# A change to a kernel

A Trainium2 kernel in raw Bass. Each change is traced through the code before it is run; then its result is given, and at the end why.

## The inputs

From the reference program:

~~~python
D_MODEL = 1024
BATCH = 1
SEQ = 256
DEPTH = 2
N_MIXERS = 2
RET_QK_DIM = 256
RET_HEADS = D_MODEL // RET_QK_DIM
RET_V_DIM = 2 * RET_QK_DIM
RET_QK = RET_HEADS * RET_QK_DIM
RET_V = RET_HEADS * RET_V_DIM
RET_CHUNK = 128
ROPE_BASE = 10000.0
DILATED_PAIRS = ((128, 1), (512, 4), (2048, 16))
ATT_GROUPS = 3
ATT_HEAD_DIM = 64
ATT_HEADS = D_MODEL // ATT_HEAD_DIM
ATT_GROUP_W = ATT_HEADS * ATT_HEAD_DIM
BAND_BLOCK = 128
NUM_BUCKETS = 32
MAX_DISTANCE = 2048
D_FF = ((8 * D_MODEL + 3 * 256 - 1) // (3 * 256)) * 256
DEEPNORM_ALPHA = (2 * DEPTH) ** 0.25
DEEPNORM_BETA = (8 * DEPTH) ** -0.25
LN_EPS = 1e-5
GN_EPS = 1e-5
GRID_W = 64
CTX_LEN = 256
N_EVEN = (DEPTH + 1) // 2
N_ODD = DEPTH // 2
C_HYENA = D_MODEL // 2
C_NA = D_MODEL - C_HYENA
NA_HEAD_DIM = 32
NA_HEADS = C_NA // NA_HEAD_DIM
NA_WIN_R = 8
NA_WIN_C = 16
NA_QB = 16
NA_BAND = NA_QB + NA_WIN_C
HYENA_ORDER = 2
HYENA_SHORT = 3
HYENA_EMB = 33
HYENA_BANDS = (HYENA_EMB - 1) // 2
HYENA_FILTER_HID = 64
def setup_inputs(seed=0):
    out = dict(first_inputs(seed))
    for name, value in second_inputs(seed + 1).items():
        if name != "x":
            out[name + "_2"] = value
    return out
def setup_inputs(seed=0):
    import zlib
    import numpy as np
    out = dict(_drawn_inputs(seed))
    spreads = {}
    factors = {'rel_bias': 2.976,
     'hy_f_b1_2': 2.698,
     'hy_f_b2_2': 2.713,
     'hy_f_freq_2': 8.0,
     'na_rpb_2': 2.863,
     'b_router_2': 2.837,
     'final_g_2': 8.535,
     'hy_short_b_2': 2.808}
    for name, (base, spread) in spreads.items():
        noise = np.random.default_rng([zlib.crc32(name.encode()), seed]).standard_normal(out[name].shape)
        drawn = base * np.exp(spread * noise) if base else spread * noise
        out[name] = __import__('jax').numpy.asarray(drawn.astype(out[name].dtype))
    for name, factor in factors.items():
        out[name] = (out[name] * factor).astype(out[name].dtype)
    return out
~~~

## The kernel

This version passes the check below. Parts that the changes do not touch are left out, as marked.

~~~python
from contextlib import ExitStack
import numpy as np
import concourse.bass as bass
from concourse import mybir
F32 = mybir.dt.float32
ALU = mybir.AluOpType
ACT = mybir.ActivationFunctionType
AX_X = mybir.AxisListType.X
P = 128
T = 256
TT = T // P
D = 1024
KD = D // P
# ... lines 14 to 18 left out
ITEMS = 12
SLOT = 2048
BANK = 512
NEG = -1.0e30
RH, RDK, RDV = 4, 256, 512
AG, AH, AHD = 3, 16, 64
BUCKETS, MAX_DIST = 32, 2048
ROWS_W = 384
DILATIONS = ((128, 1), (512, 4), (2048, 16))
HC = 512
NH, NHD = 16, 32
# ... lines 30 to 63 left out
class At:
    def __init__(self, i=None, e=None):
        self.i, self.e = i, e
    def plus(self, value, per_i, per_e=0):
        if self.i is not None:
            value = value + self.i * per_i
        if self.e is not None:
            value = value + self.e * per_e
        return value
HERE = At()
class Signal:
    def __init__(self, sem, stages, credits=0):
        self.sem = sem
        self.base = {}
        total = credits
        for name, count in stages:
            self.base[name] = total
# ... lines 81 to 86 stand in the diff
        def sb(name, shape, dt=F32):
            return ctx.enter_context(nc.sbuf_tensor(name, shape, dt))
        def sem(name):
            return ctx.enter_context(nc.semaphore(name))
        FR = mybir.dt.float32r
        raw3 = sb("raw3", [P, RING, SLOT])
        w_hi = sb("w_hi", [P, SPLIT, HALF], FR)
        w_lo = sb("w_lo", [P, SPLIT, HALF], FR)
        x_hi = sb("x_hi", [P, KD, T], FR)
        x_lo = sb("x_lo", [P, KD, T], FR)
        h_hi = sb("h_hi", [P, KD, T], FR)
        h_lo = sb("h_lo", [P, KD, T], FR)
        x_tok = sb("x_tok", [P, TT, D])
        work = sb("work", [P, TT, D])
        hid = sb("hid", [P, 2304])
# ... lines 102 to 113 left out
        router_lo = sb("router_lo", [P, KD, EXPERTS], FR)
        route = sb("route", [P, TT, 4, EXPERTS])
        over = sb("over", [P, 4, EXPERTS])
        item_pos = sb("item_pos", [P, TT, ITEMS])
        item_gate = sb("item_gate", [P, TT, ITEMS])
        table_f = sb("table_f", [P, ITEMS])
        table = sb("table", [P, ITEMS], mybir.dt.int32)
        pairs = sb("pairs", [P, 2, EXPERTS, EXPERTS])
# ... lines 122 to 127 stand in the diff
        def carve(at, *shape):
            n = int(np.prod(shape))
            assert at + n <= BIG
            v = big[:, at:at + n]
            if len(shape) == 1:
                return v
            names = "abcd"[:len(shape)]
            kw = {k: s for k, s in zip(names[1:], shape[1:])}
            return v.rearrange(f"p ({' '.join(names)}) -> p {' '.join(names)}", **kw)
# ... lines 137 to 145 left out
        r_tmp = carve(19200, 2, T)
        r_y = carve(0, TT, RH * RDV)
        ada_raw = carve(8192, ADA_SLOTS, SLOT)
# ... lines 149 to 160 stand in the diff
        b_rows = carve(1024, ROWS_W)
        y_k = carve(0, 2, 2, 2, HC)
        y_dft = carve(4096, 4, 2, T)
# ... lines 164 to 206 left out
        split_free = sem("split_free")
# ... lines 208 to 212 left out
        bias_in = [sem(f"bias_in{i}") for i in range(2)]
# ... lines 214 to 233 left out
        PROJ = [("ret_in", 24), ("att_in", 36), ("w_in", 16), ("four_a", 8), ("four_y", 4)]
        proj_saved = Signal(sem("proj_saved"), PROJ, credits=6)
# ... lines 236 to 238 left out
        silu_done = Signal(sem("silu_done"), GLU, credits=1)
        h_ready = Signal(sem("h_ready"), GLU)
        h_turned = Signal(sem("h_turned"), GLU)
        h_high = Signal(sem("h_high"), GLU)
        h_cut = Signal(sem("h_cut"), GLU, credits=1)
# ... lines 244 to 260 left out
        HEADS = [("att", 2 * AH), ("nat", 2 * NH)]
        scored = Signal(sem("scored"), HEADS)
        negmax = Signal(sem("negmax"), HEADS)
        probs = Signal(sem("probs"), HEADS)
        probs_t = Signal(sem("probs_t"), HEADS)
# ... lines 266 to 271 stand in the diff
        router_cut = sem("router_cut")
        selg_ready = sem("selg_ready")
        conv_f, conv_y, conv_t, conv_out = sem("conv_f"), sem("conv_y"), sem("conv_t"), sem("conv_out")
# ... lines 275 to 278 left out
        def used(stage, n):
            return SPLIT + 2 * (FIRST_BLOCK[stage] + n) + 2
        block = ctx.enter_context(nc.Block())
        @block.sync
        def _(sp):
            def load(stage, n, src, at=HERE):
                b = FIRST_BLOCK[stage] + n
                if b < RING:
                    pass
                elif b < FIRST_BLOCK["moe"]:
                    sp.wait_ge(split_ready, at.plus(2 * (b - RING) + 2, 12))
                elif n < RING_E and at.e is None:
                    sp.wait_ge(split_ready, 2 * (b - n))
                    if n == 0:
                        sp.wait_ge(x_ready.sem, x_ready.after("m2", 1))
                else:
                    sp.wait_ge(split_ready, at.plus(2 * (b - RING_E) + 2, 12, 84))
                k = src.shape[1]
                sp.dma_start(raw(SLOT_OF[b]).rearrange("p (k w) -> p k w", k=k), src
                             ).then_inc(landed[SLOT_OF[b]], 16)
            def wide(w, c0, half):
                return w.rearrange("(k p) n -> p k n", p=P)[:, 4 * half:4 * half + 4, bass.ds(c0, 512)]
            def narrow(w, c0):
                return w.rearrange("(k p) n -> p k n", p=P)[:, :, bass.ds(c0, 256)]
# ... lines 303 to 329 left out
            for b in range(12):
                if b >= ADA_SLOTS:
                    sp.wait_ge(ada_used, b - ADA_SLOTS + 1)
# ... lines 333 to 337 left out
            for b in range(16):
                load("ret_in", 8 + b, wide(a["ret_w_in"], 2048 + (b // 2) * 512, b % 2))
            for b in range(8):
                load("ret_out", b, down(a["ret_w_out"], 2 * b))
            def ffn(stage, layer):
                up = a["ffn_w_up"][layer, :, :]
                dn = a["ffn_w_down"][layer, :, :]
                load_glu(stage, 5, (narrow(up, 2560), narrow(up, FFN + 2560), down(dn, 20)),
# ... lines 346 to 357 stand in the diff
            for b in range(10):
                load("w_in", b, narrow(a["w_in_2"], b * 256))
            for b in range(2):
                load("w_in", 10 + b, wide(a["w_in_2"], 2560, b))
            for b in range(4):
                load("mix_out", b, down(a["w_mix_out_2"], 2 * b))
            load_glu("ffn2", 5, (narrow(a["ffn_w1_2"], 2560), narrow(a["ffn_w3_2"], 2560), down(a["ffn_w2_2"], 20)),
                     lambda j, half: wide(a["ffn_w1_2"], j * 512, half),
# ... lines 366 to 377 left out
            sp.wait_ge(table_ready, 1)
# ... lines 379 to 382 left out
            for b in range(AHEAD):
                sp.wait_ge(split_ready, count * 84 + (2 * (FIRST_BLOCK["moe"] + b - RING_E) + 2))
                sp.dma_start(raw(b).rearrange("p (k w) -> p k w", k=4), w1[:, 0:4, 0:512]).then_inc(landed[b], 16)
# ... lines 386 to 390 left out
        def _(pool):
# ... lines 392 to 401 left out
            def link(ins):
                steps[0] += 1
                ins.then_inc(ada_step, 1)
                pool.wait_ge(ada_step, steps[0])
# ... lines 406 to 433 left out
            def load_gate(hl, used_by):
# ... lines 435 to 437 left out
                bias = a["b_ada_2"][hl // 2, (hl % 2) * 3072 + 2048:(hl % 2) * 3072 + 3072]
                pool.dma_start(ln_gb[:, 1, :], bias.partition_broadcast(P)).then_inc(ln_in, 16)
# ... lines 440 to 450 left out
            pool.dma_start(b_mask[0:AG * AH, :], a["rel_mask"]).then_inc(aux["bias_consts"], 16)
            pool.wait_ge(ada_ready, 1)
            modulation(1)
            pool.wait_ge(rows_saved, 1)
            pool.dma_start(rows_dram, b_rows[0:AG * AH, :]).then_inc(aux["rows_out"], 16)
            load_ln(2)
# ... lines 457 to 463 stand in the diff
            load_ln(3)
            save_gate(0)
            save_gate(1)
            pool.wait_ge(fm_saved.sem, fm_saved.after("att", 3))
# ... lines 468 to 481 left out
            for h in range(NH):
                if h >= 2:
                    pool.wait_ge(scored.sem, scored.after("nat", 2 * (h - 2) + 1))
                for r in range(2):
                    at = h * 15 * 31 + (WIN_R - 4 + r) * 31 + WIN_C - GRID_W
                    pool.dma_start(n_bias[64 * r:64 * r + 64, h % 2, :].rearrange("p (r c) -> p r c", c=GRID_W),
                                   bass.AP(a["na_rpb_2"].tensor, at, [[1, GRID_W], [31, 6], [1, GRID_W]])
                                   ).then_inc(bias_in[h % 2], 16)
                if h == 0:
                    pool.wait_ge(aux["n_mask"], 16)
                pool.wait_ge(bias_in[h % 2], 16 * (AH // 2) + 32 * (h // 2 + 1))
# ... lines 493 to 504 left out
        def _(pe):
            mm = nc.tensor.matmul
# ... lines 507 to 510 left out
            def cut_block(stage, n, at=HERE):
                return [[v.rearrange("p (k w) -> p k w", k=4) for v in half_block(stage, n, h, at)] for h in range(2)]
            def mm3(dst, lhs, rhs, start, stop):
                mm(dst, lhs[0], rhs[0], start=start, stop=False)
                mm(dst, lhs[0], rhs[1], start=False, stop=False)
                return mm(dst, lhs[1], rhs[0], start=False, stop=stop)
            def x_tile(k, t):
                return x_hi[:, k, t * P:(t + 1) * P], x_lo[:, k, t * P:(t + 1) * P]
            def x_all(k):
                return x_hi[:, k, :], x_lo[:, k, :]
            def column_tile(w, k, cols):
                return w[k // 4][0][:, k % 4, cols], w[k // 4][1][:, k % 4, cols]
# ... lines 523 to 532 left out
            def project_wide(stage, n, g, tiles, free=True, at=HERE):
                base = PROJ_BASE[stage]
                for t in range(len(tiles)):
                    pe.wait_ge(proj_saved.sem, at.plus(base + g + t + 1, 6))
                for q in range(4):
                    hi, lo = (v.rearrange("p (k w) -> p k w", k=2) for v in half_block(stage, n + q // 2, q % 2, at))
                    for t, tile in enumerate(tiles):
                        for k in range(2):
                            kk = 2 * q + k
                            last = mm3(ps[:, 2 + (base + g + t) % 6, :], tile(kk), (hi[:, k, :], lo[:, k, :]),
                                       kk == 0, kk == KD - 1)
                    last.then_inc(split_free, 1)
            def accumulate(stage, n, lhs, k0, start, stop, at=HERE, tiles=TT):
                for k in range(2):
                    hi, lo = half_block(stage, n, k, at)
# ... lines 548 to 555 left out
            def glu(stage, units, odd, tiles, lhs, at=HERE, per_item=0, after_second=None,
# ... lines 557 to 559 left out
                def columns(n, q0, bank, at):
                    for q in (q0, q0 + 1):
                        hi, lo = (v.rearrange("p (k w) -> p k w", k=2) for v in half_block(stage, n, q % 2, at))
# ... lines 563 to 662 left out
            tok_tiles = [lambda k, t=t: x_tile(k, t) for t in range(TT)]
# ... lines 664 to 666 left out
            for h in range(RH):
# ... lines 668 to 677 left out
                for t in range(TT):
                    bank = 1 + (2 * h + t) % 4
# ... lines 680 to 691 left out
            for part in range(2):
                transposes(f"ret{part}", r_y[:, :, part * D:(part + 1) * D], KD, first_bank=4)
                pe.wait_ge(fm_saved.sem, fm_saved.after(f"ret{part}", 3))
                for b in range(4 * part, 4 * part + 4):
                    accumulate("ret_out", b, x_tile, 2 * (b % 4), b == 0, b == 7)
            def first_block_ffn(xa, stage):
# ... lines 698 to 700 left out
                glu(stage, 5, True, TT, x_tile)
# ... lines 702 to 705 left out
            mm(ps[0:AG * AH, 7, 0:ROWS_W], b_tab[0:BUCKETS, 0:AG * AH], b_hot[0:BUCKETS, :],
               start=True, stop=True).then_inc(rows_ready, 1)
            transposes("x2", x_tok, KD)
# ... lines 709 to 728 stand in the diff
                    if h:
                        pe.wait_ge(probs.sem, probs.after(stage, u - 2))
                    scores(h, it).then_inc(scored.sem, 1)
                score(0, 0)
                score(0, 1)
                for h in range(nh):
                    for it in range(2):
                        u = 2 * h + it
                        pe.wait_ge(probs.sem, probs.after(stage, u))
                        if h:
                            pe.wait_ge(probs_fm.sem, probs_fm.after(stage, u - 2))
                        for q in range(n_tr[it]):
                            last = nc.tensor.transpose(psf[:, pt_bank[it] * BANK + q * P:pt_bank[it] * BANK + (q + 1) * P],
                                                       probs_of(it)[:, q * P:(q + 1) * P], ident)
                        last.then_inc(probs_t.sem, 1)
                        if h + 1 < nh:
                            score(h + 1, it)
                    for it in range(2):
                        u = 2 * h + it
                        pe.wait_ge(probs_fm.sem, probs_fm.after(stage, u))
                        if h:
# ... lines 750 to 777 stand in the diff
            for b in range(4):
                accumulate("att_out", b, x_tile, 2 * b, b == 0, b == 3)
            first_block_ffn("x3", "ffn1")
# ... lines 781 to 784 left out
            mm(ps[0:HID, 0, 0:T], y_w12[0:EMB, 0, :], y_feat[0:EMB, :], start=True, stop=True).then_inc(hy_pe, 1)
            pe.wait_ge(hy_act, 1)
            mm(ps[0:HID, 1, 0:T], y_w12[0:HID, 1, :], y_arg[0:HID, 2, :], start=True, stop=True).then_inc(hy_pe, 1)
# ... lines 788 to 800 left out
            for o in range(2):
                pe.wait_ge(hy_dve, 13 + o)
                for part in range(2):
                    for f in range(2):
                        bank = 4 * (o % 2) + 2 * part + f
# ... lines 806 to 818 left out
            g0 = PROJ_BASE["w_in"]
            g = g0
            for b in range(10):
# ... lines 822 to 826 left out
                for f in range(2):
                    wf = [column_tile(w, k, slice(f * P, (f + 1) * P)) for k in range(KD)]
                    dst = ps[:, 2 + (g + f) % 6, 0:T] if wide_k else ps[:, 2 + g % 6, f * T:(f + 1) * T]
# ... lines 830 to 946 left out
            def scatter(nth):
                pe.wait_ge(yc_ready, nth + 1)
                for t in range(TT):
                    for half in range(2):
                        bank = (2, 3, 5, 7)[2 * t + half]
# ... lines 952 to 973 left out
        def _(act):
            steps = [0]
            def link(ins):
                steps[0] += 1
                ins.then_inc(act_step, 1)
                act.wait_ge(act_step, steps[0])
            def ahead(stage, n, at=HERE):
                b = FIRST_BLOCK[stage] + n + AHEAD
                act.wait_ge(landed[SLOT_OF[b]],
                            at.plus(LANDING[b], 32 if b < FIRST_BLOCK["moe"] else 16, 112))
                for h in range(2):
                    m = 2 * (b) + h
# ... lines 986 to 995 stand in the diff
                    act.wait_ge(modulated.sem, modulated.after(stage, q))
                    nc.scalar.activation(hi[:, 2 * q:2 * q + 2, :], mod_tmp[:, 2 * q:2 * q + 2, :], ACT.Copy
                                         ).then_inc(fm_hi.sem, 1)
# ... lines 999 to 1009 left out
            def glu(stage, units, odd, tiles, at=HERE, per_item=0, before_last=None):
                def high(u, at, width=4):
                    act.wait_ge(h_turned.sem, at.plus(h_turned.after(stage, u), 1, per_item))
                    src = psf[:, 6 * BANK:6 * BANK + width * tiles * P].rearrange("p (f t) -> p f t", f=width)
                    nc.scalar.activation(h_hi[:, 0:width, 0:tiles * P], src, ACT.Copy).then_inc(h_high.sem, 1)
                def silu(u, n, at, width=512):
                    act.wait_ge(split_free, at.plus(used(stage, n), 12, 84))
# ... lines 1017 to 1049 left out
            g0 = PROJ_BASE["ret_in"]
            for b in range(8):
                ahead("ret_in", b)
                act.wait_ge(split_free, used("ret_in", b))
                nc.scalar.activation(r_raw[:, b, :, :].rearrange("p f t -> p (f t)"), ps[:, 2 + (g0 + b) % 6, :],
                                     ACT.Copy).then_inc(proj_saved.sem, 1)
            for nb in range(8):
                ahead("ret_in", 8 + 2 * nb)
                ahead("ret_in", 9 + 2 * nb)
                act.wait_ge(split_free, used("ret_in", 8 + 2 * nb + 1))
                for t in range(TT):
                    dst = (r_v if nb < 4 else r_gate)[:, t, (nb % 4) * BANK:(nb % 4 + 1) * BANK]
                    nc.scalar.activation(dst, ps[:, 2 + (g0 + 8 + 2 * nb + t) % 6, :],
                                         ACT.Copy if nb < 4 else ACT.Silu).then_inc(proj_saved.sem, 1)
# ... lines 1064 to 1070 left out
            save_fm("ret1", 4, first_bank=4)
# ... lines 1072 to 1074 left out
            ahead("ret_out", 7)
            save_fm("x1", 4)
            glu("ffn0", 5, True, TT)
# ... lines 1078 to 1103 stand in the diff
                        u = 2 * h + it
                        act.wait_ge(negmax.sem, negmax.after(stage, u))
                        if h:
                            act.wait_ge(probs_t.sem, probs_t.after(stage, u - 2))
# ... lines 1108 to 1116 stand in the diff
            ahead("att_out", 3)
            save_fm("x3", 4)
            glu("ffn1", 5, True, TT)
# ... lines 1120 to 1141 left out
            for b in range(10):
                ahead("w_in", b)
                act.wait_ge(split_free, used("w_in", b))
                if b < 8:
                    dst = z_raw[:, 2 * b:2 * b + 2, :] if b < 6 else n_q[:, 2 * (b - 6):2 * (b - 6) + 2, :]
                    nc.scalar.activation(dst.rearrange("p f t -> p (f t)"), ps[:, 2 + g % 6, :], ACT.Copy,
                                         scale=1.0 if b < 6 else NHD ** -0.5).then_inc(proj_saved.sem, 1)
# ... lines 1149 to 1201 left out
            with act.Fori(0, count) as e:
                at = At(None, e)
                def next_high():
                    act.wait_ge(split_free, at.plus(used("moe", 37), 0, 84))
                    item_high(e + 2)
                glu("moe", 7, False, 1, at, per_item=7, before_last=next_high)
                act.wait_ge(split_free, at.plus(used("moe", 41), 0, 84))
# ... lines 1209 to 1211 left out
                nc.scalar.activation(m_selt, ps[:, 7, 0:T], ACT.Copy).then_inc(yc_ready, 1)
            rms("fin", x_tok, x_of("moe", 0))
        @block.vector
        def _(dve):
            V = nc.vector
            steps = [0]
            def link(ins):
                steps[0] += 1
                ins.then_inc(dve_step, 1)
                dve.wait_ge(dve_step, steps[0])
            V.memset(stat[:, 5:6], 0.0).then_inc(split_free, SPLIT)
# ... lines 1223 to 1225 left out
            V.memset(stat[:, 2:3], 0.0).then_inc(proj_saved.sem, 6)
            V.memset(stat[:, 4:5], 0.0).then_inc(acc_read.sem, 4)
            def ahead(stage, n, at=HERE):
                b = FIRST_BLOCK[stage] + n + AHEAD
                for h in range(2):
                    m = 2 * (b) + h
# ... lines 1232 to 1243 stand in the diff
                for t in range(TT):
                    for half in range(2):
                        c = slice(half * 512, half * 512 + 512)
                        V.scalar_tensor_tensor(work[:, t, c], x_tok[:, t, c], ALPHA, ps[:, 2 * t + half, :],
# ... lines 1248 to 1264 left out
            def rms_scale(stage, src, dst):
# ... lines 1266 to 1269 left out
                for t in range(TT):
                    dve.wait_ge(roots.sem, roots.after(stage, t))
                    link(V.reciprocal(stat[:, 22 + t:23 + t], stat[:, 20 + t:21 + t]))
                    ins = V.tensor_scalar(dst[:, t, :], src[:, t, :], stat[:, 22 + t:23 + t], None, ALU.mult)
                    if stage == "fin":
                        link(ins)
                        ins = V.tensor_tensor(dst[:, t, :], dst[:, t, :], ln_gb[:, 0, :], ALU.mult)
                    ins.then_inc(x_ready.sem, 1)
            def modulate(stage, src, hl, which, hi, lo):
# ... lines 1279 to 1282 left out
                dst = f_x if hi is None else mod_tmp
                for q in range(4):
                    dve.wait_ge(transposed.sem, transposed.after(stage, q))
                    for c in (2 * q, 2 * q + 1):
                        ins = V.tensor_scalar(dst[:, c, :], ps[:, q, (c % 2) * T:(c % 2 + 1) * T],
# ... lines 1288 to 1311 left out
            def glu(stage, units, odd, tiles, at=HERE, per_item=0, after_first=None, after_second=None,
                    before_last=None):
                def low(u, at, width=4):
                    dve.wait_ge(h_high.sem, at.plus(h_high.after(stage, u), 1, per_item))
                    src = psf[:, 6 * BANK:6 * BANK + width * tiles * P].rearrange("p (f t) -> p f t", f=width)
# ... lines 1317 to 1357 left out
            def save_modulation(hl):
                dve.wait_ge(ada_turned, hl + 1)
                n = 1 if hl else 2
                src = ps[:, 4 if hl else 6, 0:48].rearrange("p (f c) -> p f c", c=2)
# ... lines 1362 to 1391 left out
            def group_norm(u):
                h, t = u // 2, u % 2
                bank = 1 + u % 4
# ... lines 1395 to 1423 left out
            save_fm("x1", 4)
            glu("ffn0", 5, True, TT)
            layer_norm("ffn0", "x2", 1, used("ffn0", 32))
            save_modulation(1)
            ahead("ffn0", 32)
            dve.wait_ge(rows_ready, 1)
# ... lines 1430 to 1438 stand in the diff
                    if h:
                        dve.wait_ge(probs.sem, probs.after(stage, 2 * (h - 1) + it))
                    link(V.reduce_max(stat[:, 44 + it:45 + it], scores_of(it), AX_X))
                    V.tensor_scalar(stat[:, 40 + it:41 + it], stat[:, 44 + it:45 + it], -1.0, None, ALU.mult
                                    ).then_inc(negmax.sem, 1)
                row_max(0, 0)
                row_max(0, 1)
                for h in range(nh):
                    for it in range(2):
                        u = 2 * h + it
                        dve.wait_ge(probs_t.sem, probs_t.after(stage, u))
                        if h:
                            dve.wait_ge(mixed.sem, mixed.after(stage, u - 2))
                        V.tensor_copy(pt_of(it), pt_psum(it)).then_inc(probs_fm.sem, 1)
                        if h + 1 < nh:
                            row_max(h + 1, it)
                    for it in range(2):
                        u = 2 * h + it
                        link(V.reciprocal(stat[:, 46 + it:47 + it], stat[:, 42 + it:43 + it]))
# ... lines 1458 to 1468 stand in the diff
            ahead("att_out", 3)
            save_fm("x3", 4)
            glu("ffn1", 5, True, TT)
            layer_norm("ffn1", "x4", 3, used("ffn1", 32))
# ... lines 1473 to 1492 left out
            for o in range(2):
                dve.wait_ge(hy_pe, 11 + o)
                link(V.tensor_scalar(y_rn[:, o, :], ps[:, 2 + o, :], RMS_EPS, None, ALU.add))
                V.reciprocal(y_rn[:, o, :], y_rn[:, o, :]).then_inc(hy_dve, 1)
# ... lines 1497 to 1501 left out
            for o in range(2):
                dve.wait_ge(hy_pe, 13 + o)
                for part in range(2):
                    for f in range(2):
                        ins = V.tensor_tensor(y_k[:, o, part, f, :], ps[:, 4 * (o % 2) + 2 * part + f, :],
# ... lines 1507 to 1709 left out
PROJ_BASE = {"ret_in": 0, "att_in": 24, "w_in": 60, "four_a": 76, "four_y": 84}
# ... lines 1711 to 1728 left out
    rows = [np.where((dist >= 0) & (dist % dil == 0) & (dist <= win), 0.0, NEG) for win, dil in DILATIONS]
# ... lines 1730 to 1790 left out
    ins = {n: nc.dram_tensor(f"in_{n}", v.shape, _mybir.dt.float32, kind="ExternalInput").ap()
           for n, v in arrays.items()}
# ... lines 1793 to 1796 left out
~~~

## The check

Each version is built for the chip and then run in the instruction-level simulator with its race detector on. The run must end, and the outputs must be finite and agree with the reference within bounds. A version can fail by a data race, a semaphore race, a deadlock, NaN or inf, wrong values, a read of memory that it has not written, or a refusal by the build. The simulator fills memory that was never written with NaN and refuses most reads of bytes that still belong to an earlier tile.

## Change 1, to the kernel above

~~~diff
--- before.py
+++ after.py
@@ -81,6 +81,11 @@
             total += count
     def after(self, stage, k=0):
         return self.base[stage] + k + 1
+def att_blocks(h):
+    if h >= 12:
+        return ()
+    first = 9 * (h // 4 + 1) + (0, 3, 5, 7)[h % 4]
+    return tuple(range(first, first + (3, 2, 2, 2)[h % 4]))
 def build(nc, a, out):
     ctx = ExitStack()
     with ctx:
@@ -122,6 +127,9 @@
         gates = sb("gates", [P, TT, EXPERTS])
         BIG = 20032
         big = sb("big", [P, BIG])
+        big_at = nc.sbuf_base - 4 * BIG
+        def over_big(name, at, *shape):
+            return nc.alloc_sbuf_tensor_at(name, [P, *shape], FR, offset=big_at + 4 * at)
         ps = ctx.enter_context(nc.psum_tensor("ps", [P, 8, BANK], F32))
         ident, rev, ones, tri, iota = (sq[:, i, :] for i in range(5))
         psf = ps[:, :, :].rearrange("p b n -> p (b n)")
@@ -149,12 +157,22 @@
         ada_rows = carve(0, 3 * D)
         def ada_acc(hl, bank):
             return carve((0 if hl == 2 else 4096) + bank * BANK, BANK)
-        a_q = carve(0, 24, T)
-        a_k = carve(6144, 24, T)
-        a_v = carve(12288, TT, AG * D)
+        a_q_hi = over_big("a_q_hi", 0, 2, 2 * AG, T)
+        a_q_lo = over_big("a_q_lo", 3072, 2, 2 * AG, T)
+        a_k_hi = over_big("a_k_hi", 6144, 2, 2 * AG, T)
+        a_k_lo = over_big("a_k_lo", 9216, 2, 2 * AG, T)
+        a_v = over_big("a_v", 12288, 2, 2, TT, AG * T)
         a_p = hid[:, 0:1152]
-        a_pt = hid[:, 1152:2304]
+        a_pt_hi = h_hi[:, :, :].rearrange("p k t -> p (k t)")
+        a_pt_lo = h_lo[:, :, :].rearrange("p k t -> p (k t)")
+        a_stat = sb("a_stat", [P, 6, AH])
         a_bias = carve(18432, 2, AG, T)
+        def as_rows(v):
+            return v.rearrange("p k (t i) -> p (k t) i", i=P)
+        def reversed_rows(v):
+            return v.rearrange("p k (t i) -> p (k t) i", i=P)[:, :, ::-1]
+        def turned(v, quad, g):
+            return reversed_rows(v[:, quad % 2, 2 * g:2 * g + 2, :])
         b_hot = carve(0, 384)
         b_tab = carve(384, 48)
         b_mask = carve(512, ROWS_W)
@@ -266,6 +284,9 @@
         probs_fm = Signal(sem("probs_fm"), HEADS)
         mixed = Signal(sem("mixed"), HEADS)
         head_saved = Signal(sem("head_saved"), HEADS)
+        probs_hi = Signal(sem("probs_hi"), HEADS)
+        qkv_hi = sem("qkv_hi")
+        att_scaled = sem("att_scaled")
         masked = sem("masked")
         hy_pe, hy_dve, hy_act = sem("hy_pe"), sem("hy_dve"), sem("hy_act")
         tok_saved = sem("tok_saved")
@@ -346,12 +367,9 @@
                          lambda j, half: wide(up, j * 512, half), lambda j, half: wide(up, j * 512 + FFN, half),
                          lambda k: down(dn, k * 2))
             ffn("ffn0", 0)
-            with sp.Fori(0, 4) as i:
-                for b in range(6):
-                    load("att_in", b, narrow(a["attn_w_in"], i * 1536 + b * 256), At(i))
-            with sp.Fori(0, 2) as i:
-                for b in range(6):
-                    load("att_in", 24 + b, wide(a["attn_w_in"], i * 1536 + (6144 + (b // 2) * 512), b % 2), At(i))
+            for n in range(36):
+                quad, part, g = n // 9, n % 9 // 3, n % 3
+                load("att_in", n, narrow(a["attn_w_in"], part * AG * D + g * D + quad * T))
             for b in range(4):
                 load("att_out", b, down(a["attn_w_out"], 2 * b))
             ffn("ffn1", 1)
@@ -457,7 +475,7 @@
             pool.wait_ge(aux["rows_out"], 16)
             for h in range(AH):
                 if h >= 2:
-                    pool.wait_ge(scored.sem, scored.after("att", 2 * (h - 2) + 1))
+                    pool.wait_ge(negmax.sem, negmax.after("att", 2 * (h - 2) + 1))
                 pool.dma_start(a_bias[:, h % 2, :, :],
                                bass.AP(rows_dram.tensor, h * ROWS_W, [[1, P], [AH * ROWS_W, AG], [1, T]])
                                ).then_inc(bias_in[h % 2], 16)
@@ -709,20 +727,20 @@
             pe.wait_ge(fm_saved.sem, fm_saved.after("x2", 3))
             pe.wait_ge(rows_saved, 1)
             pe.wait_ge(ada_saved, 8)
-            g0 = PROJ_BASE["att_in"]
-            with pe.Fori(0, 4) as i:
-                for b in range(6):
-                    w = cut_block("att_in", b, At(i))
-                    pe.wait_ge(proj_saved.sem, g0 + b + 1 + i * 6)
-                    for f in range(2):
-                        for k in range(KD):
-                            last = mm3(ps[:, 2 + (g0 + b) % 6, f * T:(f + 1) * T],
-                                       column_tile(w, k, slice(f * P, (f + 1) * P)), x_all(k), k == 0, k == KD - 1)
-                    last.then_inc(split_free, 2)
-            with pe.Fori(0, 2) as i:
-                for b in range(3):
-                    project_wide("att_in", 24 + 2 * b, 24 + 2 * b, tok_tiles, at=At(i))
-            pe.wait_ge(proj_saved.sem, proj_saved.after("att_in", 35))
+            def att_block(n):
+                part, bank = n % 9 // 3, 6 + n % 2
+                w = cut_block("att_in", n)
+                if n >= 2:
+                    pe.wait_ge(proj_saved.sem, proj_saved.after("att_in", n - 2))
+                for f in range(2):
+                    for k in range(KD):
+                        if part < 2:
+                            last = mm3(ps[:, bank, f * T:(f + 1) * T], column_tile(w, k, slice(f * P, (f + 1) * P)),
+                                       x_all(k), k == 0, k == KD - 1)
+                        else:
+                            last = mm3(ps[:, bank, f * T:(f + 1) * T], x_tile(k, f), column_tile(w, k, slice(0, T)),
+                                       k == 0, k == KD - 1)
+                last.then_inc(split_free, 2)
             def heads(stage, nh, scores, n_tr, pt_bank, probs_of, pt_of, mix):
                 def score(h, it):
                     u = 2 * h + it
@@ -750,28 +768,63 @@
                             pe.wait_ge(head_saved.sem, head_saved.after(stage, u - 2))
                         mix(h, it, pt_of(it)).then_inc(mixed.sem, 1)
             def att_scores(h, it):
-                if it == 0:
-                    pe.wait_ge(bias_in[h % 2], 16 * (h // 2 + 1))
+                quad, f, r = h // 4, h % 4 // 2, h % 2 * AHD
                 n = (it + 1) * P
-                at = it * BANK
+                pe.wait_ge(proj_saved.sem, proj_saved.after("att_in", 9 * quad + 5))
+                if h:
+                    pe.wait_ge(negmax.sem, negmax.after("att", 2 * (h - 1) + it))
                 for g in range(AG):
-                    f, r = g * 8 + h // 2, (h % 2) * AHD
-                    o = psf[:, at + g * n:at + (g + 1) * n]
-                    mm(o, a_q[r:r + AHD, f, it * P:(it + 1) * P], a_k[r:r + AHD, f, 0:n], start=True, stop=False)
-                    last = mm(o, rev, a_bias[:, h % 2, g, T - n:T], start=False, stop=True)
-                return last
-            def att_mix(h, it, pt):
-                n = it + 1
-                for g in range(AG):
-                    for j in range(n):
-                        q = g * n + j
-                        last = mm(ps[:, 6 + it, 0:AHD], pt[:, q * P:(q + 1) * P],
-                                  a_v[:, j, g * D + h * AHD:g * D + (h + 1) * AHD],
-                                  start=q == 0, stop=q == AG * n - 1)
-                return last
-            heads("att", AH, att_scores, (3, 6), (3, 4), lambda it: a_p[:, 384 * it:384 + 768 * it],
-                  lambda it: a_pt[:, 384 * it:384 + 768 * it], att_mix)
-            pe.wait_ge(head_saved.sem, head_saved.after("att", 2 * AH - 1))
+                    at = it * BANK + g * n
+                    q = [v[r:r + AHD, quad % 2, 2 * g + f, it * P:(it + 1) * P] for v in (a_q_hi, a_q_lo)]
+                    k = [v[r:r + AHD, quad % 2, 2 * g + f, 0:n] for v in (a_k_hi, a_k_lo)]
+                    last = mm3(psf[:, at:at + n], q, k, True, True)
+                last.then_inc(scored.sem, 1)
+            def att_turn(h, it):
+                u = 2 * h + it
+                pe.wait_ge(probs.sem, probs.after("att", u))
+                if h:
+                    pe.wait_ge(head_saved.sem, head_saved.after("att", u - 2))
+                for q in range(AG * (it + 1)):
+                    o = (3 + it) * BANK + q * P
+                    last = nc.tensor.transpose(psf[:, o:o + P], a_p[:, 384 * it + q * P:384 * it + (q + 1) * P], ident)
+                last.then_inc(probs_t.sem, 1)
+            def att_mix(h, it):
+                u, quad, n = 2 * h + it, h // 4, it + 1
+                if h % 4 == 0:
+                    pe.wait_ge(proj_saved.sem, proj_saved.after("att_in", 9 * quad + 8))
+                pe.wait_ge(probs_fm.sem, probs_fm.after("att", u))
+                at = 3 * BANK + 384 if it == 0 else 4 * BANK + 768
+                both = psf[:, at:at + 2 * AHD].rearrange("p (a c) -> p a c", a=2)
+                for q in range(AG * n):
+                    g, j = q // n, q % n
+                    c = g * T + h % 4 * AHD
+                    o = 384 * it + q * P
+                    mm(both, a_pt_hi[:, o:o + P], a_v[:, quad % 2, :, j, c:c + AHD], start=q == 0, stop=False)
+                for q in range(AG * n):
+                    g, j = q // n, q % n
+                    c = g * T + h % 4 * AHD
+                    o = 384 * it + q * P
+                    last = mm(psf[:, at:at + AHD], a_pt_lo[:, o:o + P], a_v[:, quad % 2, 0, j, c:c + AHD],
+                              start=False, stop=q == AG * n - 1)
+                last.then_inc(mixed.sem, 1)
+            for n in range(9):
+                att_block(n)
+            att_scores(0, 0)
+            att_scores(0, 1)
+            for h in range(AH):
+                att_turn(h, 0)
+                att_turn(h, 1)
+                blocks = att_blocks(h)
+                for n in blocks[:1]:
+                    att_block(n)
+                if h + 1 < AH:
+                    att_scores(h + 1, 0)
+                    att_scores(h + 1, 1)
+                att_mix(h, 0)
+                att_mix(h, 1)
+                for n in blocks[1:]:
+                    att_block(n)
+            pe.wait_ge(att_scaled, TT)
             transposes("att", work, KD)
             pe.wait_ge(fm_saved.sem, fm_saved.after("att", 3))
             wait_acc("att_out")
@@ -986,10 +1039,11 @@
                     act.wait_ge(split_free, at.plus(m + 1, 12, 84))
                     nc.scalar.activation(w_hi[:, m % SPLIT, :], raw(SLOT_OF[b])[:, h * HALF:(h + 1) * HALF], ACT.Copy
                                          ).then_inc(hi_ready, 1)
-            def save_fm(stage, n, first_bank=0, k0=0, hi=x_hi):
+            def save_fm(stage, n, first_bank=0, k0=0, hi=x_hi, rows=as_rows):
                 for q in range(n):
                     act.wait_ge(transposed.sem, transposed.after(stage, q))
-                    nc.scalar.activation(hi[:, k0 + 2 * q:k0 + 2 * q + 2, :], ps[:, first_bank + q % 4, :], ACT.Copy
+                    nc.scalar.activation(rows(hi[:, k0 + 2 * q:k0 + 2 * q + 2, :]),
+                                         ps[:, first_bank + q % 4, :].rearrange("p (a i) -> p a i", i=P), ACT.Copy
                                          ).then_inc(fm_hi.sem, 1)
             def save_modulated(stage, hi=x_hi):
                 for q in range(4):
@@ -1078,26 +1132,53 @@
             root("ln1")
             ahead("ffn0", 32)
             save_fm("x2", 4)
-            g0 = PROJ_BASE["att_in"]
             act.wait_ge(aux["rows_out"], 16)
-            for part in range(2):
-                with act.Fori(0, 2) as i:
-                    for b in range(6):
-                        ahead("att_in", 12 * part + b, At(i))
-                        act.wait_ge(split_free, used("att_in", 12 * part + b) + i * 12)
-                        dst = (a_k if part else a_q).rearrange("p f t -> p (f t)")
-                        nc.scalar.activation(dst[:, bass.ds(i * 3072 + b * BANK, BANK)], ps[:, 2 + (g0 + b) % 6, :],
-                                             ACT.Copy, scale=1.0 if part else AHD ** -0.5).then_inc(proj_saved.sem, 1)
-            v_flat = a_v.rearrange("p t n -> p (t n)")
-            with act.Fori(0, 2) as i:
-                for b in range(3):
-                    ahead("att_in", 24 + 2 * b, At(i))
-                    ahead("att_in", 25 + 2 * b, At(i))
-                    act.wait_ge(split_free, used("att_in", 24 + 2 * b + 1) + i * 12)
-                    for t in range(TT):
-                        nc.scalar.activation(v_flat[:, bass.ds(i * 1536 + t * AG * D + b * BANK, BANK)],
-                                             ps[:, 2 + (g0 + 24 + 2 * b + t) % 6, :], ACT.Copy
-                                             ).then_inc(proj_saved.sem, 1)
+            def att_high(n):
+                quad, part, g = n // 9, n % 9 // 3, n % 3
+                ahead("att_in", n)
+                act.wait_ge(split_free, used("att_in", n))
+                if quad >= 2:
+                    act.wait_ge(mixed.sem, mixed.after("att", 8 * (quad - 1) - 1))
+                src = ps[:, 6 + n % 2, :]
+                if part == 0:
+                    ins = nc.scalar.activation(turned(a_q_hi, quad, g), src.rearrange("p (a i) -> p a i", i=P), ACT.Copy,
+                                               scale=AHD ** -0.5)
+                elif part == 1:
+                    ins = nc.scalar.activation(a_k_hi[:, quad % 2, 2 * g:2 * g + 2, :],
+                                               src.rearrange("p (f t) -> p f t", f=2), ACT.Copy)
+                else:
+                    ins = nc.scalar.activation(a_v[:, quad % 2, 0, :, g * T:(g + 1) * T],
+                                               src.rearrange("p (t c) -> p t c", t=TT), ACT.Copy)
+                ins.then_inc(qkv_hi, 1)
+            def att_exp(h, it):
+                u = 2 * h + it
+                act.wait_ge(negmax.sem, negmax.after("att", u))
+                p = a_p[:, 384 * it:384 + 768 * it]
+                nc.scalar.activation(p, p, ACT.Exp, bias=a_stat[:, it, h:h + 1], scale=-1.0,
+                                     accum_out=a_stat[:, 2 + it, h:h + 1]).then_inc(probs.sem, 1)
+            def att_probs(h, it):
+                u = 2 * h + it
+                act.wait_ge(probs_t.sem, probs_t.after("att", u))
+                if h:
+                    act.wait_ge(mixed.sem, mixed.after("att", u - 2))
+                o, n = (3 + it) * BANK, 384 * (it + 1)
+                nc.scalar.activation(a_pt_hi[:, 384 * it:384 * it + n], psf[:, o:o + n], ACT.Copy
+                                     ).then_inc(probs_hi.sem, 1)
+            for n in range(9):
+                att_high(n)
+            att_exp(0, 0)
+            att_exp(0, 1)
+            for h in range(AH):
+                att_probs(h, 0)
+                att_probs(h, 1)
+                blocks = att_blocks(h)
+                for n in blocks[:1]:
+                    att_high(n)
+                if h + 1 < AH:
+                    att_exp(h + 1, 0)
+                    att_exp(h + 1, 1)
+                for n in blocks[1:]:
+                    att_high(n)
             def heads(stage, nh, scores_of, probs_of):
                 for h in range(nh):
                     for it in range(2):
@@ -1108,9 +1189,7 @@
                             act.wait_ge(head_saved.sem, head_saved.after(stage, u - 2))
                         nc.scalar.activation(probs_of(it), scores_of(it), ACT.Exp, bias=stat[:, 40 + it:41 + it],
                                              accum_out=stat[:, 42 + it:43 + it]).then_inc(probs.sem, 1)
-            heads("att", AH, lambda it: psf[:, BANK * it:BANK * it + 384 * (it + 1)],
-                  lambda it: a_p[:, 384 * it:384 + 768 * it])
-            save_fm("att", 4)
+            save_fm("att", 4, rows=reversed_rows)
             for b in range(3):
                 ahead("att_out", b)
             root("ln2")
@@ -1232,12 +1311,12 @@
                     dve.wait_ge(hi_ready, at.plus(m + 1, 12, 84))
                     V.tensor_tensor(w_lo[:, m % SPLIT, :], raw(SLOT_OF[b])[:, h * HALF:(h + 1) * HALF],
                                     w_hi[:, m % SPLIT, :].bitcast(F32), ALU.subtract).then_inc(split_ready, 1)
-            def save_fm(stage, n, first_bank=0, k0=0):
+            def save_fm(stage, n, first_bank=0, k0=0, rows=as_rows):
                 for q in range(n):
                     dve.wait_ge(fm_hi.sem, fm_hi.after(stage, q))
-                    V.tensor_tensor(x_lo[:, k0 + 2 * q:k0 + 2 * q + 2, :],
-                                    ps[:, first_bank + q % 4, :].rearrange("p (k t) -> p k t", k=2),
-                                    x_hi[:, k0 + 2 * q:k0 + 2 * q + 2, :].bitcast(F32), ALU.subtract
+                    V.tensor_tensor(rows(x_lo[:, k0 + 2 * q:k0 + 2 * q + 2, :]),
+                                    ps[:, first_bank + q % 4, :].rearrange("p (a i) -> p a i", i=P),
+                                    rows(x_hi[:, k0 + 2 * q:k0 + 2 * q + 2, :]).bitcast(F32), ALU.subtract
                                     ).then_inc(fm_saved.sem, 1)
             def layer_norm(stage, xs, n, acc):
                 dve.wait_ge(split_free, acc)
@@ -1430,9 +1509,73 @@
             V.tensor_tensor(b_rows[0:AG * AH, :], ps[0:AG * AH, 7, 0:ROWS_W], b_mask[0:AG * AH, :], ALU.add
                             ).then_inc(rows_saved, 1)
             save_fm("x2", 4)
-            with dve.Fori(0, 6) as i:
-                for b in range(6):
-                    ahead("att_in", b, At(i))
+            def att_low(n):
+                quad, part, g = n // 9, n % 9 // 3, n % 3
+                ahead("att_in", n)
+                dve.wait_ge(qkv_hi, n + 1)
+                src = ps[:, 6 + n % 2, :]
+                if part == 0:
+                    ins = V.scalar_tensor_tensor(turned(a_q_lo, quad, g), src.rearrange("p (a i) -> p a i", i=P),
+                                                 AHD ** -0.5, turned(a_q_hi, quad, g).bitcast(F32),
+                                                 ALU.mult, ALU.subtract)
+                elif part == 1:
+                    c = slice(2 * g, 2 * g + 2)
+                    ins = V.tensor_tensor(a_k_lo[:, quad % 2, c, :], src.rearrange("p (f t) -> p f t", f=2),
+                                          a_k_hi[:, quad % 2, c, :].bitcast(F32), ALU.subtract)
+                else:
+                    c = slice(g * T, (g + 1) * T)
+                    ins = V.tensor_tensor(a_v[:, quad % 2, 1, :, c], src.rearrange("p (t c) -> p t c", t=TT),
+                                          a_v[:, quad % 2, 0, :, c].bitcast(F32), ALU.subtract)
+                ins.then_inc(proj_saved.sem, 1)
+            def att_max(h, it):
+                u, n = 2 * h + it, (it + 1) * P
+                dve.wait_ge(scored.sem, scored.after("att", u))
+                if it == 0:
+                    dve.wait_ge(bias_in[h % 2], 16 * (h // 2 + 1))
+                if h:
+                    dve.wait_ge(probs_t.sem, probs_t.after("att", u - 2))
+                V.tensor_tensor_reduce(a_p[:, 384 * it:384 + 768 * it].rearrange("p (g n) -> p g n", g=AG),
+                                       psf[:, it * BANK:it * BANK + AG * n].rearrange("p (g n) -> p g n", g=AG),
+                                       a_bias[:, h % 2, :, T - n:T], -1.0, 3.0e38, ALU.add, ALU.min,
+                                       a_stat[:, it, h:h + 1]).then_inc(negmax.sem, 1)
+            def att_probs(h, it):
+                u = 2 * h + it
+                dve.wait_ge(probs_hi.sem, probs_hi.after("att", u))
+                o, n = (3 + it) * BANK, 384 * (it + 1)
+                c = slice(384 * it, 384 * it + n)
+                V.tensor_tensor(a_pt_lo[:, c], psf[:, o:o + n], a_pt_hi[:, c].bitcast(F32), ALU.subtract
+                                ).then_inc(probs_fm.sem, 1)
+            def att_save(h, it):
+                u = 2 * h + it
+                dve.wait_ge(mixed.sem, mixed.after("att", u))
+                at = 3 * BANK + 384 if it == 0 else 4 * BANK + 768
+                V.reduce_sum(work[:, it, h * AHD:(h + 1) * AHD],
+                             psf[:, at:at + 2 * AHD].rearrange("p (a c) -> p c a", a=2), AX_X
+                             ).then_inc(head_saved.sem, 1)
+            for n in range(9):
+                att_low(n)
+            att_max(0, 0)
+            att_max(0, 1)
+            for h in range(AH):
+                att_probs(h, 0)
+                att_probs(h, 1)
+                blocks = att_blocks(h)
+                for n in blocks[:1]:
+                    att_low(n)
+                if h + 1 < AH:
+                    att_max(h + 1, 0)
+                    att_max(h + 1, 1)
+                att_save(h, 0)
+                att_save(h, 1)
+                for n in blocks[1:]:
+                    att_low(n)
+            dve.wait_ge(probs.sem, probs.after("att", 2 * AH - 1))
+            dve.wait_ge(head_saved.sem, head_saved.after("att", 2 * AH - 1))
+            link(V.reciprocal(a_stat[:, 4:6, :], a_stat[:, 2:4, :]))
+            for t in range(TT):
+                w = work[:, t, :].rearrange("p (h c) -> p h c", h=AH)
+                V.tensor_tensor(w, w, a_stat[:, 4 + t, :].unsqueeze(2).broadcast_to([P, AH, AHD]), ALU.mult
+                                ).then_inc(att_scaled, 1)
             def heads(stage, nh, hd, scores_of, pt_psum, pt_of, out_bank, dst):
                 def row_max(h, it):
                     dve.wait_ge(scored.sem, scored.after(stage, 2 * h + it))
@@ -1458,11 +1601,7 @@
                         dve.wait_ge(mixed.sem, mixed.after(stage, u))
                         V.tensor_scalar(dst(h, it), ps[:, out_bank + it, 0:hd], stat[:, 46 + it:47 + it], None,
                                         ALU.mult).then_inc(head_saved.sem, 1)
-            heads("att", AH, AHD, lambda it: psf[:, BANK * it:BANK * it + 384 * (it + 1)],
-                  lambda it: psf[:, (3 + it) * BANK:(3 + it) * BANK + 384 * (it + 1)],
-                  lambda it: a_pt[:, 384 * it:384 + 768 * it], 6,
-                  lambda h, it: work[:, it, h * AHD:(h + 1) * AHD])
-            save_fm("att", 4)
+            save_fm("att", 4, rows=reversed_rows)
             for b in range(3):
                 ahead("att_out", b)
             layer_norm("att_out", "x3", 2, used("att_out", 3))
~~~

### Trace

1. Hunks in order.
- `att_blocks(h)`: schedules blocks 9 to 35.
- `over_big`: FR tensors placed over `big`.
- Quad-buffered q/k/v in hi/lo, `a_pt` moved onto `h_hi`/`h_lo`, new `a_stat`, reversed-row helpers.
- Semaphores `probs_hi`, `qkv_hi`, `att_scaled`.
- Sync: 36 narrow loads.
- Pool: bias reuse waits on `negmax` instead of `scored`.
- PE: `att_block` in banks 6/7; scores in banks 0 to 2; turns in banks 3 to 5; mixes in the tails of banks 3 and 5.
- ACT: `att_high`, `att_exp`, `att_probs`; `save_fm` gains `rows`.
- DVE: `att_low`, `att_max`, `att_probs`, `att_save`, a final scaling, and the `rows` form.

2. Space over `big`. Each q/k tensor holds 2·6·256 = 3072 floats, at 0, 3072, 6144 and 9216. `a_v` holds 2·2·2·768 = 6144 at 12288 and ends at 18432, where `a_bias` starts; that one takes 1536 and ends at 19968, inside 20032. `big_at = nc.sbuf_base - 4 * BIG` is taken directly after `big` is allocated. `big` occupies 80128 bytes, a multiple of 64, so rounding inserts no gap if the base is the running pointer. `a_stat` costs 384 bytes; the total cannot be formed from the printed lines.

3. Schedule. h=0 gives first=9, blocks 9,10,11; h=1: 12,13; h=2: 14,15; h=3: 16,17; h=4: 18,19,20; h=11: 27+7=34, blocks 34,35. With the initial nine, each of 0..35 occurs once in ascending order, on PE, ACT and DVE alike. The weight ring therefore keeps its order.

4. Counts. `att_block` adds 2 to `split_free`: 72 over the stage. The old code gave 24·2 + 6·4 = 72. DVE adds 36 to `proj_saved`, the old ACT total. `proj_saved.after("att_in", n)` is 6+24+n+1 = 31+n. The last wait, n=35, is 66, which `att_mix(12, 0)` requires, so the removed final PE wait is replaced. Could the change of incrementing engine confuse a wait? ACT's `ret_in` increments finish long before DVE's, since those lie behind x2's `fm_hi`; ACT's `w_in` ones follow the att `save_fm`, behind `transposed` after `att_scaled`.

5. Data chosen by a load. Column `part*3072 + g*1024 + quad*256` is heads 4·quad to 4·quad+3 of group g. Head 6: quad 1, f=1, r=0, column 256+128 = 384 = 6·64. For v, `c = g*T + h%4*AHD` = g·256+128, also head 6. `cut_block` yields 4×256 per half, matching a narrow block. `ahead`'s `LANDING` and `SLOT_OF` tables are left out; they are indexed by block as before.

6. First writes into `big`. `a_q_hi` covers `b_hot`, `b_tab`, `b_mask` and `b_rows`. ACT still executes `act.wait_ge(aux["rows_out"], 16)` before the first `att_high`, and PE computed the rows before its blocks. The Pool's `modulation(1)` precedes that DMA. DVE's low parts follow `qkv_hi`, so inherit the order. Banks 6/7 at blocks 0 and 1: PE waits for `rows_saved`, `ada_saved` 8 and x2's `fm_saved`. No earlier reader is left.

7. Banks 6/7 later: n=9 waits for `after(7)`. DVE increments it after reading, and DVE read only after ACT's `qkv_hi`. ACT may read bank 6+(n+1)%2 while DVE reads 6+n%2; these differ. For f=1 the `start` clears the bank's bits, but f=0 is complete and only bits are cleared, as the Trainium skill's PSUM page says of `first_mm`.

8. Scores. it=0 fills columns 0..384 of bank 0; it=1 fills 512..1280, pieces of 256, none crossing a bank. `att_scores(h+1, it)` waits for `negmax(h, it)`, whose instruction is the reader of that PSUM. For h=3 it needs proj 14; block 14 ran at h=2. For h=0 it needs proj 5. Each g is a closed three-product group, K=64 at partition 0 or 64 for both operands.

9. Sign and bias. The old `rev` product reversed the bias rows. Now `turned` stores query 127-p at row p, so row p pairs with `a_bias[p]` directly. `tensor_tensor_reduce` with scale -1 and min from 3e38 gives -(s+b) and minus the maximum; `Exp` with scale -1 and that bias gives exp(s+b-max). A masked 1e30 stays under 3e38 and exponentiates to 0. The operands are one PSUM and one SBUF tensor, legal for the engine.

10. `a_p` reuse: `att_max(h+1,it)` has u-2 = (h,it) and waits for `probs_t` of it. `a_bias[h%2]`: Pool waits for `negmax` index 2(h-2)+1, which covers both reads of head h-2; DVE waits `16*(h//2+1)` at it=0, reaching 128 at h=15. The nat wait starts from 16·8, which agrees.

11. Turns and mixes. Bank 3 holds 384 transposed columns plus 128 mix columns. it=1 holds 768 from bank 4, then 128 at bank 5 columns 256..384. Does a mix write bank 3 while ACT or DVE reads the probabilities? `att_mix` waits `probs_fm(u)`, incremented by DVE after ACT's `probs_hi`. The next turn waits `head_saved(u-2)`, so the reduction has read the mix. The mix's `start` sets bits for both 64-column halves; the lo·v_hi products accumulate in the first half only; `reduce_sum` over a adds both. All three wanted products are present.

12. `a_pt_hi` on `h_hi`: 1152 ≤ 2048. PE's earlier FFN reads of it are matmuls, which complete in order before the `probs_t` increment. Rewriting waits on `mixed(u-2)`; DVE's low half inherits that by `probs_hi`. Next, ffn1 rewrites it only after `h_turned`, later on PE.

13. Quad buffers. Block 18 at h=4 waits `mixed.after("att", 7)`, head 3's second mix, already issued by PE in the previous iteration. Block 27 waits index 15, head 7. PE completion of a mix also covers the earlier scores of those heads. Quad 1 uses the untouched half.

14. Could the three orders block? PE at h: turns, first block, scores(h+1), mixes, rest. ACT's first `att_high` needs that block; `att_exp(h+1)` needs DVE's max, which needs the scores, which need `negmax(h)`. PE's mixes need probabilities done earlier. Block 11 needs proj 9, issued by DVE before `att_max(1)`. Turn h+1 needs exp(h+1) and `head_saved(h)`, both ahead of it. Each wait points backwards. At h=15 there are no blocks and no scores.

15. End. DVE waits for all `probs` and `head_saved`, links the reciprocal, then scales `work` per head by the broadcast reciprocal. Both multiplies increment `att_scaled` to 2. PE then overwrites banks 0 to 3, all read by then. The rows are still reversed, so transposed columns are reversed; both `save_fm` calls use `reversed_rows`, which restores them in hi and lo. Ordinary calls use `as_rows`, a pure relabelling.

16. Operand forms: a step of -1 in the last dimension with dim 0 still stepping partitions is encodable. The matmul operands are all FR, written by ACT or DVE as FR; the transpose uses F32 with `ident`. Whether the builder accepts the reversed slice followed by `bitcast` is not shown by the printed lines.

17. Weighing: no fault was found. The riskiest access is the mix output sharing banks 3 and 5 with transposed probabilities, closed by `pe.wait_ge(probs_fm.sem, probs_fm.after("att", u))` and the `head_saved` wait in `att_turn`. The remaining doubt lies in the aliasing allocation and argument conventions. The forecast is a pass.

Verdict before the run: it passes the check (chance of passing: 82 in 100).

### Result

The version passed the check. It also gave the right result on a Trainium2 chip.

## Why change 1 passed

A near version failed with a data race:

~~~text
PsumBankConflict: PSUM bank conflict (core 0): DVE READ(ps) and the earlier PE WRITE(ps) both use PSUM bank 0, partitions 0-31, and nothing orders them: the earlier instruction is PE instruction #2580 and engine DVE is only synchronized with PE instructions through #2565.
Prior Instruction I-3907 :  PE Matmult out=[dt.float32@ps_set+384:[[4096, 128], [1, 64]]] in=[dt.float32r@a_v_53_set+512:[[6144, 128], [1, 64]], dt.float32r@h_lo_set+256:[[2048, 128], [1, 128]]] start_tensor_calc=False stop_tensor_calc=True tile_size=(128, 128) tile_position=(0, 0)  update:S[mixed]++1
[cut]
~~~

From that version to this one:

~~~diff
--- before.py
+++ after.py
@@ -784,5 +784,5 @@
                 pe.wait_ge(probs.sem, probs.after("att", u))
                 if h:
-                    pe.wait_ge(probs_fm.sem, probs_fm.after("att", u - 2))
+                    pe.wait_ge(head_saved.sem, head_saved.after("att", u - 2))
                 for q in range(AG * (it + 1)):
                     o = (3 + it) * BANK + q * P
@@ -794,7 +794,5 @@
                     pe.wait_ge(proj_saved.sem, proj_saved.after("att_in", 9 * quad + 8))
                 pe.wait_ge(probs_fm.sem, probs_fm.after("att", u))
-                if h:
-                    pe.wait_ge(head_saved.sem, head_saved.after("att", u - 2))
-                at = 384 if it == 0 else 2 * BANK + T
+                at = 3 * BANK + 384 if it == 0 else 4 * BANK + 768
                 both = psf[:, at:at + 2 * AHD].rearrange("p (a c) -> p a c", a=2)
                 for q in range(AG * n):
@@ -1551,5 +1549,5 @@
                 u = 2 * h + it
                 dve.wait_ge(mixed.sem, mixed.after("att", u))
-                at = 384 if it == 0 else 2 * BANK + T
+                at = 3 * BANK + 384 if it == 0 else 4 * BANK + 768
                 V.reduce_sum(work[:, it, h * AHD:(h + 1) * AHD],
                              psf[:, at:at + 2 * AHD].rearrange("p (a c) -> p c a", a=2), AX_X
~~~

The easiest place to break was where the attention mix accumulates in PSUM. PE issues `att_scores(h + 1, 0)`, then `att_mix(h, 0)`, while DVE reads those scores in `att_max(h + 1, 0)`, before `att_save(h, 0)` and its `mixed` wait.

The near version used `at = 384 if it == 0 else 2 * BANK + T`, the unused tails of score banks 0 and 2. The columns were disjoint but the banks shared. The message names a DVE read of bank 0 against PE instruction #2580, writing `ps_set+384` with `update:S[mixed]++1`. DVE was ordered only through #2565. The reader is likely `att_max` of the next head.

This version uses `at = 3 * BANK + 384 if it == 0 else 4 * BANK + 768`, columns 384 to 512 of bank 3 and 256 to 384 of bank 5. Their only other contents are the same unit's transposed probabilities. `pe.wait_ge(probs_fm.sem, probs_fm.after("att", u))` puts the mix after both reads of them. `pe.wait_ge(head_saved.sem, head_saved.after("att", u - 2))`, now in `att_turn`, keeps the next transposes behind `reduce_sum`.

The deciding rule, from the message and the Trainium skill's PSUM page, is that two engines must be ordered by bank (and quadrant), not by address.

The trace in hindsight. The forecast was right. Step 11 decided it: it placed the mixes in banks 3 and 5 and closed both directions, with `probs_fm` before the mix and `head_saved` before the next turn. Step 17 named the same access as the riskiest. With step 8, which keeps the scores in banks 0 to 2, this leaves no mix beside `att_max`, though the trace never stated that contrast. 

Step 5 left `LANDING` and `SLOT_OF` unseen. Step 12's claim about `h_turned` and step 15's about banks 0 to 3 rest on left-out lines. The result settles step 2's aliasing address and space doubt, and step 16's doubt over the reversed slice with `bitcast`.

To carry over. When a matmul result is packed into spare columns of a PSUM bank, list every other engine's access to that whole bank and find the wait ordering each in both directions; disjoint columns do not suffice.
